# A change to a kernel

A Trainium2 kernel in Tile for eight cores. Each change is traced through the code before it is run; then its result is given, and at the end why.

## The inputs

From the reference program:

~~~python
D_MODEL = 2048
BATCH = 1
SEQ = 256
DEPTH = 2
HEAD_DIM = 64
N_MIX_HEADS = D_MODEL // HEAD_DIM
A_HEADS = N_MIX_HEADS // 4
A_KV_HEADS = A_HEADS // 4
B_HEADS = N_MIX_HEADS // 4
C_HEADS = N_MIX_HEADS - A_HEADS - B_HEADS
C_KV_HEADS = C_HEADS // 4
A_W = A_HEADS * HEAD_DIM
A_KV_W = A_KV_HEADS * HEAD_DIM
B_W = B_HEADS * HEAD_DIM
C_W = C_HEADS * HEAD_DIM
C_KV_W = C_KV_HEADS * HEAD_DIM
MIX_WIDTH = A_W + B_W + C_W
IN_SIZES = [A_W, A_KV_W, A_KV_W, B_W, B_W, B_W, C_W, C_KV_W, C_KV_W]
IN_WIDTH = sum(IN_SIZES)
IN_SPLITS = [int(v) for v in np.cumsum(IN_SIZES)[:-1]]
WINDOW = 128
A_BLOCK = 128
T5_BUCKETS = 32
T5_MAX_DIST = 128
GRID_W = 64
NA_ROWS_MAX = 8
NA_COLS = 16
NA_QCOLS = 16
C_BLOCK = 128
ROPE_THETA = 10000.0
D_FF = 4 * D_MODEL
EPS = 1e-6
MASK_VALUE = -1e30
kernel_name = "hymba_style_hybrid_encoder"
_drawn_inputs = setup_float32
def setup_float32(seed: int = 0) -> dict:
    key = jax.random.key(0)
    ks = jax.random.split(key, 16)
    f32 = jnp.float32
    def nrm(k, shape, scale):
        return jax.random.normal(k, shape, f32) * scale
    return {
        "x": nrm(ks[0], (BATCH, SEQ, D_MODEL), 1.0),
        "norm_mix": 1.0 + nrm(ks[1], (DEPTH, D_MODEL), 0.02),
        "w_in": nrm(ks[2], (DEPTH, D_MODEL, IN_WIDTH), D_MODEL ** -0.5),
        "a_sink": nrm(ks[3], (DEPTH, A_HEADS), 0.5),
        "t5_table": nrm(ks[4], (T5_BUCKETS, A_HEADS), 0.5),
        "b_rpb": nrm(ks[5], (DEPTH, B_HEADS, 2 * NA_ROWS_MAX - 1, 2 * NA_COLS - 1), 0.5),
        "c_q_gain": 1.0 + nrm(ks[6], (DEPTH, HEAD_DIM), 0.02),
        "c_k_gain": 1.0 + nrm(ks[7], (DEPTH, HEAD_DIM), 0.02),
        "out_gain_a": 1.0 + nrm(ks[8], (DEPTH, A_W), 0.02),
        "out_gain_b": 1.0 + nrm(ks[9], (DEPTH, B_W), 0.02),
        "out_gain_c": 1.0 + nrm(ks[10], (DEPTH, C_W), 0.02),
        "w_o": nrm(ks[11], (DEPTH, MIX_WIDTH, D_MODEL), MIX_WIDTH ** -0.5),
        "norm_mlp": 1.0 + nrm(ks[12], (DEPTH, D_MODEL), 0.02),
        "w_up": nrm(ks[13], (DEPTH, D_MODEL, D_FF), D_MODEL ** -0.5),
        "w_down": nrm(ks[14], (DEPTH, D_FF, D_MODEL), D_FF ** -0.5),
        "norm_final": 1.0 + nrm(ks[15], (D_MODEL,), 0.02),
    }
def setup_float32(seed=0):
    import zlib
    import numpy as np
    out = dict(_drawn_inputs(seed))
    spreads = {}
    factors = {'a_sink': 8.0,
     'c_q_gain': 5.568,
     'c_k_gain': 5.201,
     'out_gain_a': 6.288,
     'out_gain_b': 6.2,
     'out_gain_c': 4.218,
     'norm_mlp': 3.061,
     'norm_final': 2.754}
    for name, (base, spread) in spreads.items():
        noise = np.random.default_rng([zlib.crc32(name.encode()), seed]).standard_normal(out[name].shape)
        drawn = base * np.exp(spread * noise) if base else spread * noise
        out[name] = __import__('jax').numpy.asarray(drawn.astype(out[name].dtype))
    for name, factor in factors.items():
        out[name] = (out[name] * factor).astype(out[name].dtype)
    return out
def setup_inputs():
    return {k: jnp.asarray(v).astype(jnp.bfloat16) for k, v in setup_float32(0).items()}
~~~

## The kernel

This version passes the check below. Parts that the changes do not touch are left out, as marked.

~~~python
import math
import ml_dtypes
import numpy as np
import concourse.bass as bass
from concourse import mybir
BF = mybir.dt.bfloat16
F32 = mybir.dt.float32
ACT = mybir.ActivationFunctionType
ALU = mybir.AluOpType
AX = mybir.AxisListType
GROUPS = [list(range(8))]
ALL = ("core_a", "core_b", "hbm")
# ... lines 13 to 27 left out
def _constants():
    bf = ml_dtypes.bfloat16
    p = np.arange(128)
    ident = np.eye(128, dtype=np.float32)
    t = np.arange(256)
    r, c = t // 64, t % 64
# ... lines 34 to 40 stand in the diff
    large = 8 + (np.log(nf / np.float32(8)) / np.float32(math.log(16.0)) * np.float32(8)).astype(np.int32)
    large = np.minimum(large, 15)
    bucket = np.where(rel > 0, 16, 0) + np.where(n < 8, n, large)
    oh = np.zeros((33, 512), np.float32)
    oh[bucket, np.arange(512)] = 1.0
    oh[32] = np.where(n <= 128, 0.0, NEG)
    sels = []
    for h in range(2):
# ... lines 49 to 55 stand in the diff
    cos = np.concatenate([np.cos(ar), np.cos(ar), np.cos(ac), np.cos(ac)], 1)
    sin = np.concatenate([-np.sin(ar), np.sin(ar), -np.sin(ac), np.sin(ac)], 1)
    cs2 = np.stack([cos, sin], 1).reshape(2, 128, 2, 64).transpose(1, 0, 2, 3).reshape(128, 256)
    blk = (p[:, None] % 16 == p[None, :] % 16).astype(np.float32)
    return cbf, oh.astype(bf), cs2.astype(np.float32), np.concatenate(sels, 1).astype(bf), blk
def kernel(tc, ins, outs):
    nc = tc.nc
    V, S, G, PE = nc.vector, nc.scalar, nc.gpsimd, nc.tensor
# ... lines 64 to 79 left out
    with cp as C, wp as W, ap_ as A, pp as PS, order:
        def bank(shape, dt=F32, name="ps"):
            return PS.tile(shape, dt, name=name, tag="bank")
        def after(dma, prev):
            if prev is not None:
                tc.add_manual_dep(
                    dma.ins,
                    prev.ins.name,
                    mybir.DependencyInfo(mybir.DependencyClass.Sync, mybir.DependencyReason.DATA),
                    reason="load order",
                )
# ... lines 91 to 94 left out
        cb = C.tile([128, cbf_np.shape[1]], BF, name="cb")
        cf = C.tile([128, cf_np.shape[1]], F32, name="cf")
        oh = C.tile([33, 512], BF, name="oh")
# ... lines 98 to 101 left out
        t5c = C.tile([33, 1], BF, name="t5c")
        V.memset(t5c[:], 1.0)
        nc.scalar.dma_start(out=cb[:, 0:128], in_=cbf_d[:, 0:128])
        nc.scalar.dma_start(out=vec0[:], in_=ins["norm_mix"][0, :].rearrange("(a b) -> a b", b=128))
# ... lines 106 to 118 stand in the diff
        gd(out=cf[:], in_=cf_d[:, :])
# ... lines 120 to 127 stand in the diff
            return d
        def load_win(l, chunks, depth):
            w = W.tile([128, 16, 640], BF, name=f"win{l}", tag="win")
            pid = pid_sp
            k0 = 0
            for n in chunks:
                ks = slice(k0, k0 + n)
                src = win_d[l, k0 * 128 : (k0 + n) * 128, :].rearrange("(k p) c -> p k c", p=128)
# ... lines 136 to 145 left out
                for i, (d0, width, off) in enumerate(pieces):
                    eng, rank = engs[i % len(engs)]
                    bulk(w[:, ks, d0 : d0 + width], src[:, :, bass.ds(off(rank), width)], depth, eng)
            return w
        def load_wo(l):
            w = W.tile([128, 16, 256], BF, name=f"wo{l}", tag=f"wo{l}")
            src = ins["w_o"]
            bulk(w[0:64, 0:8, :], src[l, 0:512, :].rearrange("(r p) c -> p r c", p=64))
# ... lines 154 to 192 stand in the diff
        cosT = cf[:, 0:256].rearrange("p (t k d) -> p t k d", t=2, k=2)
        eps = C.tile([128, 1], F32, name="eps")
        V.memset(eps[:], EPS)
        identf = C.tile([128, 128], F32, name="identf")
        V.tensor_copy(identf[:], ident)
        def rsqrt(out, in_, scale):
            np_ = in_.shape[0]
            S.activation(out, in_, ACT.Ln, bias=eps[0:np_, :], scale=scale)
            S.activation(out, out, ACT.Exp, scale=-0.5)
        g0p = bank([128, 16], BF, "g0p")
# ... lines 203 to 249 stand in the diff
            ps = bank([128, 4, 256], BF, "xps")
            for tt in range(2):
                for k in range(4):
# ... lines 253 to 272 left out
        for tt in range(2):
            S.activation(junk[:], xt[tt][:], ACT.Square, accum_out=ss0[:, tt : tt + 1])
        rsqrt(rs0[:], ss0[:], 1.0 / 2048)
        er0 = A.tile([128, 2], F32, name="er0")
# ... lines 277 to 289 left out
            cg = C.tile([128, 2, 3, 64], F32, name=f"cg{l}", tag="cg")
# ... lines 291 to 303 left out
        gd(out=sink_b[:], in_=ins["a_sink"][:, :].rearrange("l o -> o l").to_broadcast([128, 2]))
        vec = C.tile([10, 128], BF, name="vec")
        gd(out=vec[0:2, 0:64], in_=ins["out_gain_a"][:, :])
        gd(out=vec[0:2, 64:128], in_=ins["out_gain_b"][:, :])
        gd(out=vec[2:4, :], in_=ins["out_gain_c"][:, :])
        gd(out=vec[4:8, :], in_=ins["norm_mlp"][:, :].rearrange("l (a b) -> (l a) b", b=128))
        gd(out=vec[8:10, :], in_=ins["norm_mix"][1, bass.ds(pid_g * 256, 256)].rearrange("(a b) -> a b", b=128))
        xo = A.tile([128, 2, 256], BF, name="xo")
# ... lines 312 to 314 left out
        V.tensor_scalar(nsink[:], sink_b[:], -1.0, None, op0=ALU.mult)
        bias_b_mask(0, V)
        class Layer:
            pass
# ... lines 319 to 325 stand in the diff
                        start=kt == 0,
                        stop=kt == 15 and (lo is None or h == 0),
                        skip_group_check=True,
                    )
                if lo is not None:
                    PE.matmul(
                        pq[1][:, 64:256],
                        lhsT=lo(kt),
                        rhs=rhs_w[:, kt, 384:576],
                        start=False,
# ... lines 336 to 379 stand in the diff
            for i in range(2):
                PE.transpose(tp[:, i, :], L.qk[tt][:, i, :], ident)
# ... lines 382 to 398 stand in the diff
                    skip_group_check=True,
                )
            qk_transpose_ab(L, 1)
            for qt in range(2):
                for j in range(2):
                    hs = slice(64 * j, 64 * j + 64)
                    PE.matmul(
                        sab[j][:, qt, :],
                        lhsT=L.qkT[hs, 0, qt * 128 : (qt + 1) * 128],
                        rhs=L.qkT[hs, 1, :],
                        start=False,
                        stop=True,
# ... lines 411 to 417 stand in the diff
                        lhsT=L.cT[:, j, qt * 128 : (qt + 1) * 128],
                        rhs=L.cT[:, 2, :],
                        start=j == 0,
                        stop=True,
                        skip_group_check=True,
                    )
            nma = [A.tile([128, 2], F32, name=f"nma{h}") for h in range(2)]
            nmc = [A.tile([128, 2], F32, name=f"nmc{qt}") for qt in range(2)]
            pr = [[A.tile([128, 256], BF, name=f"pr{h}{qt}") for qt in range(2)] for h in range(4)]
            sm = [A.tile([128, 4], F32, name=f"sm{qt}") for qt in range(2)]
# ... lines 428 to 432 left out
            pts = {}
            def expo(h, qt):
                src, m = (sab[h][:, qt, :], nma[h][:, qt : qt + 1]) if h < 2 else (
# ... lines 436 to 442 stand in the diff
                for u, (h, qt) in enumerate(units):
                    for kt in range(2):
                        PE.transpose(pt[:, u, kt, :], pr[h][qt][:, kt * 128 : (kt + 1) * 128], ident)
                t = A.tile([128, n, 2, 128], BF, name=f"pts{key}")
                V.tensor_copy(t[:], pt[:])
                for u, k in enumerate(units):
                    pts[k] = t[:, u]
# ... lines 450 to 471 left out
            def send(qt, c):
                mp = bank([128, 128], BF, "mps")
                PE.transpose(mp[:], mix[qt][:, 2 * c : 2 * c + 2, :].rearrange("p a b -> p (a b)"), ident)
                mt = A.tile([128, 128], BF, name=f"mt{qt}{c}")
                gain = gv[:, 2 * c + l : 2 * c + l + 1]
                if c == 0:
                    S.activation(mt[:], mp[:], ACT.Copy, scale=gain)
                else:
                    V.tensor_scalar(mt[:], mp[:], gain, None, op0=ALU.mult)
                gm = A.tile([128, 8, 128], BF, name=f"gm{qt}{c}")
                with tc.collective(replica_groups=GROUPS, shared_outs=[gm[:]], sems=1, stream=f"o{qt}{c}") as cc:
                    i0 = cc.remote_dma_broadcast_einops(
                        gm[:], mt[:], remote_sem=cc.sems[0], repeat="R p f -> S p R f"
                    )
                    cc.wait_inc(cc.sems[0], i0, acquire=[gm[:]])
                return gm
            def send_squares(qt):
                V.tensor_reduce(oss[qt][:], sqm[qt][:], axis=AX.X, op=ALU.add)
                gs = A.tile([128, 8, 4], F32, name=f"gs{qt}")
                with tc.collective(replica_groups=GROUPS, shared_outs=[gs[:]], sems=1, stream=f"s{qt}") as cc:
                    i1 = cc.remote_dma_broadcast_einops(
                        gs[:], oss[qt][:], remote_sem=cc.sems[0], repeat="R p f -> S p R f"
                    )
                    cc.wait_inc(cc.sems[0], i1, acquire=[gs[:]])
                return gs
# ... lines 497 to 517 stand in the diff
            ab0 = send(0, 0)
            expo(2, 1)
            weighted(0, 1)
            squares(0, 1)
            p_transpose("b1", [(1, 1)])
            c0 = send(0, 1)
            expo(3, 1)
            weighted(1, 0)
            squares(1, 0)
            s0 = send_squares(0)
            p_transpose("c1", [(2, 1), (3, 1)])
# ... lines 529 to 537 stand in the diff
            V.tensor_reduce(t4[:], gs[:].rearrange("p r c -> p c r"), axis=AX.X, op=ALU.add)
# ... lines 539 to 574 stand in the diff
            rs = A.tile([128, 1], F32, name=name)
            rsqrt(rs[:], st[:], 1.0 / 2048)
            if not with_er:
                return rs
            er = A.tile([128, 1], F32, name=f"er{name}")
# ... lines 580 to 582 left out
            def __init__(self, l, tt, gab, gc, gs):
                self.l, self.tt, self.gab, self.gc, self.gs = l, tt, gab, gc, gs
            def ab(self, rs=range(8)):
                w = wo[self.l]
                if rs.start == 0:
                    self.pab = [bank([128, 256], F32, f"pab{h}") for h in range(2)]
                for r in rs:
                    for h in range(2):
                        hs = slice(64 * h, 64 * h + 64)
                        PE.matmul(
                            self.pab[h][:], lhsT=self.gab[hs, r, :], rhs=w[hs, r, :], start=r == 0, stop=r == 7
                        )
# ... lines 595 to 607 left out
        class Up:
            def __init__(self, l, tt, gx):
                self.l, self.gx = l, gx
                self.u2 = A.tile([128, 8, 128], BF, name=f"u2_{tt}")
# ... lines 612 to 633 left out
            def bank(self, b):
                self.mm(b, range(4))
            def u2_mul(self, b, us):
                V.tensor_tensor(self.u2[:, 4 * b : 4 * b + 4, :], us[:], us[:], op=ALU.mult)
        class Down:
# ... lines 639 to 656 stand in the diff
        pqs = [[bank([128, 320], F32, f"qps{h}") for h in range(2)] for tt in range(2)]
        def lhs0(tt):
            return lambda kt: hT0[kt // 4][:, kt % 4, tt * 128 : (tt + 1) * 128]
        def low0(tt):
            return lambda kt: hTl[kt // 4][:, kt % 4, tt * 128 : (tt + 1) * 128]
# ... lines 662 to 707 stand in the diff
        for b in range(8):
            after(
                gd(
                    out=gfin[b * 16 : (b + 1) * 16, :],
                    in_=ins["norm_final"][b * 256 : (b + 1) * 256].unsqueeze(0).to_broadcast([16, 256]),
                ),
                gate,
            )
# ... lines 716 to 742 stand in the diff
            return r2
        ups[0].bank(1)
        r2s = [square(x_scale(gsxs[0], "rsx0"))]
        ups[1].bank(0)
        r2s.append(square(x_scale(gsxs[1], "rsx1")))
# ... lines 748 to 783 stand in the diff
            G.tensor_copy(xb[:], x[:, tt, :])
            xr = A.tile([128, 256], BF, name=f"xr{tt}")
            with tc.collective(replica_groups=GROUPS, shared_outs=[xr[:]], sems=1, stream=f"xr{tt}") as cc:
                i0 = cc.remote_dma_broadcast_einops(
                    xr[:], xb[:], remote_sem=cc.sems[0], rearrange="R (S i) f -> S (R i) f"
# ... lines 789 to 805 stand in the diff
                for h in range(2):
# ... lines 807 to 813 stand in the diff
                        skip_group_check=True,
                    )
        def finish_start(tt):
            y = bank([128, 256], F32, "yps")
            PE.matmul(y[:], lhsT=ident, rhs=xrs[tt][:], start=True, stop=False, skip_group_check=True)
            return y
        def finish(tt, y):
# ... lines 821 to 832 left out
            with tc.collective(
                replica_groups=GROUPS, shared_outs=[al[0][:], al[1][:]], sems=2, stream=f"f{tt}"
            ) as cc:
                inc = [
                    cc.remote_dma_broadcast_einops(
                        al[h][:],
                        fin[64 * h : 64 * h + 64, :],
                        remote_sem=cc.sems[h],
# ... lines 841 to 845 left out
                for h in range(2):
                    cc.wait_inc(cc.sems[h], inc[h], acquire=[al[h][:]])
# ... lines 848 to 851 left out
        r2s = [square(x_scale(gsxs[0], "rsx0"))]
        ups[1].bank(0)
        r2s.append(square(x_scale(gsxs[1], "rsx1")))
        ups[1].bank(1)
        u2 = [u.u2 for u in ups]
        parts = [A.tile([128, 2048], BF, name=f"part{tt}", tag=f"xt{tt}") for tt in range(2)]
# ... lines 858 to 874 stand in the diff
~~~

## The check

Each version is built for the chip and then run in the instruction-level simulator with its race detector on. The run must end, and the outputs must be finite and agree with the reference within bounds. A version can fail by a data race, a semaphore race, a deadlock, NaN or inf, wrong values, a read of memory that it has not written, or a refusal by the build. The simulator fills memory that was never written with NaN and refuses most reads of bytes that still belong to an earlier tile. Tile gives a tile its slot at its first write; tiles of one tag take their slots in the order in which the code first writes them, while other ready work may be reordered; a deadlock over slots is found when the kernel is built.

## Change 1, to the kernel above

~~~diff
--- before.py
+++ after.py
@@ -34,7 +34,7 @@
     cs = np.clip(c - 8, 0, 48)
     valid = (c[None, :] >= cs[:, None]) & (c[None, :] < cs[:, None] + 16)
     mask_b = np.where(valid, 0.0, NEG).astype(np.float32)
-    mask_b = mask_b.reshape(2, 128, 256).transpose(1, 0, 2).reshape(128, 512)
+    mask_b = mask_b.reshape(2, 128, 256)[:, ::-1].transpose(1, 0, 2).reshape(128, 512)
     rel = np.arange(512) - 255
     n = np.abs(rel)
     nf = np.maximum(n, 1).astype(np.float32)
@@ -49,7 +49,7 @@
         s = np.zeros((128, 32), np.float32)
         s[p, h * 16 + p % 16] = 1.0
         sels.append(s)
-    cbf = np.concatenate([ident, mask_b], 1).astype(bf)
+    cbf = np.concatenate([ident, ident[::-1], mask_b], 1).astype(bf)
     freqs = (10000.0 ** (-np.arange(0, 32, 2, dtype=np.float64) / 32)).astype(np.float32)
     ar = (r.astype(np.float32)[:, None] * freqs[None]).astype(np.float32)
     ac = (c.astype(np.float32)[:, None] * freqs[None]).astype(np.float32)
@@ -106,13 +106,13 @@
         nc.scalar.dma_start(out=t5c[0:32, :], in_=ins["t5_table"][:, :])
         nc.scalar.dma_start(out=oh[:], in_=oh_d[:, :])
         gd = nc.gpsimd.dma_start
-        urpb = [C.tile([64, 7, 128], BF, name=f"urpb{l}") for l in range(2)]
-        V.memset(urpb[0][:], 0.0)
-        def rpb_load(l, eng):
-            return eng.dma_start(
-                out=urpb[l][:, :, 48:79], in_=ins["b_rpb"][l, 0, 4:11, :].unsqueeze(0).to_broadcast([64, 7, 31])
+        rows = C.tile([1, 3, 512], BF, name="rows")
+        V.memset(rows[:, 1:3], 0.0)
+        for l in range(2):
+            gd(
+                out=rows[:, 1 + l, 48:496].rearrange("p (a b) -> p a b", b=64)[:, :, 0:31],
+                in_=ins["b_rpb"][l, 0, 4:11, :].unsqueeze(0),
             )
-        rpb_load(0, nc.gpsimd)
         gq_b = C.tile([128, 2, 2, 64], BF, name="gq_b")
         for i, nm in enumerate(("c_q_gain", "c_k_gain")):
             gd(out=gq_b[:, i, :, :], in_=ins[nm][:, :].unsqueeze(0).to_broadcast([128, 2, 64]))
@@ -120,8 +120,9 @@
         gd(out=cb[:, 128:], in_=cbf_d[:, 128:])
         win_d = ins["w_in"]
         throttle = []
-        def bulk(out, in_, depth=3, eng=None):
+        def bulk(out, in_, depth=3, eng=None, gate=None):
             d = (eng or nc.sync).dma_start(out=out, in_=in_)
+            after(d, gate)
             if len(throttle) >= depth:
                 after(d, throttle[-depth])
             throttle.append(d)
@@ -154,39 +155,42 @@
             bulk(w[64:128, 0:8, :], src[l, 512:1024, :].rearrange("(r p) c -> p r c", p=64))
             bulk(w[:, 8:16, :], src[l, 1024:2048, :].rearrange("(r p) c -> p r c", p=128))
             return w
-        def load_up(l):
-            ws = []
-            for q in range(4):
-                w = W.tile([128, 16, 256], BF, name=f"wup{l}{q}", tag=f"wup{q}")
+        def load_up(l, gate=None):
+            ws = wup[l] or [W.tile([128, 16, 256], BF, name=f"wup{l}{q}", tag=f"wup{q}") for q in range(4)]
+            wup[l] = ws
+            for q in range(4) if l == 0 else ((0, 1) if gate is None else (2, 3)):
+                w = ws[q]
                 for h in range(4):
                     bulk(
                         w[:, h * 4 : h * 4 + 4, :],
                         ins["w_up"][l, h * 512 : (h + 1) * 512, q * 256 : (q + 1) * 256].rearrange(
                             "(k p) c -> p k c", p=128
                         ),
-                    )
-                ws.append(w)
-            return ws
-        def load_dn(l):
-            ws = []
-            for j in range(4):
-                w = W.tile([128, 8, 512], BF, name=f"wdn{l}{j}", tag=f"wdn{j}")
+                        gate=gate,
+                    )
+                    gate = None
+        def load_dn(l, js, gate=None):
+            ws = wdn[l] or [W.tile([128, 8, 512], BF, name=f"wdn{l}{j}", tag=f"wdn{j}") for j in range(4)]
+            wdn[l] = ws
+            for j in js:
+                w = ws[j]
                 for h in range(4):
                     bulk(
                         w[:, h * 2 : h * 2 + 2, :],
                         ins["w_down"][l, h * 256 : (h + 1) * 256, j * 512 : (j + 1) * 512].rearrange(
                             "(k p) c -> p k c", p=128
                         ),
-                    )
-                ws.append(w)
-            return ws
-        win = [load_win(0, (3, 4, 4, 5), 8), None]
+                        gate=gate,
+                    )
+                    gate = None
+        win = [load_win(0, (3, 4, 4, 3, 2), 8), None]
         S.preload_act_table_set("natural_log_exp_and_others")
         wo = [load_wo(0), None]
-        wup = [load_up(0), None]
-        wdn = [load_dn(0), None]
+        wup, wdn = [None, None], [None, None]
+        load_up(0)
         ident = cb[:, 0:128]
-        mask_b = cb[:, 128:640]
+        flip = cb[:, 128:256]
+        mask_b = cb[:, 256:768]
         sel = C.tile([128, 64], BF, name="sel")
         sels = [sel[:, 0:32], sel[:, 32:64]]
         blk = C.tile([128, 128], F32, name="blk")
@@ -203,47 +207,29 @@
         PE.transpose(g0p[:], vec0[:], ident[0:16, 0:16])
         g0 = C.tile([128, 16], F32, name="g0")
         V.tensor_copy(g0[:], g0p[:])
-        t5b = C.tile([33, 128], BF, name="t5b")
-        V.tensor_copy(t5b[:], t5c[:].to_broadcast([33, 128]))
-        tps = bank([128, 512], F32, "t5ps")
-        PE.matmul(tps[:], lhsT=t5b[:], rhs=oh[:], start=True, stop=True)
-        t5w = C.tile([128, 512], BF, name="t5w")
-        V.tensor_copy(t5w[:], tps[:])
-        d5 = nc.dram_tensor("d5", [130 * 512], BF)
+        tps = bank([1, 512], F32, "t5ps")
+        PE.matmul(tps[:], lhsT=t5c[:], rhs=oh[:], start=True, stop=True)
+        V.tensor_copy(rows[:, 0], tps[:])
+        rows_d = nc.dram_tensor("rows_d", [3 * 512], BF)
         biasAB = [C.tile([128, 2, 2, 256], BF, name=f"bias{l}") for l in range(2)]
-        dBs = [nc.dram_tensor(f"dB{l}", [66 * 896], BF) for l in range(2)]
-        def bias_b_write(l, eng):
-            return eng.dma_start(
-                out=dBs[l][0 : 64 * 896].rearrange("(p f) -> p f", p=64),
-                in_=urpb[l][:].rearrange("p a b -> p (a b)"),
-            )
-        def bias_b_read(l, eng):
-            for qt in range(2):
-                for r2 in range(2):
-                    off = (3 - (2 * qt + r2)) * 128 + 63
-                    eng.dma_start(
-                        out=biasAB[l][r2 * 64 : r2 * 64 + 64, 1, qt, :].rearrange("p (a b) -> p a b", a=4),
-                        in_=dBs[l][off : off + 64 * 895]
-                        .rearrange("(p f) -> p f", p=64)[:, 0:512]
-                        .rearrange("p (a b) -> p a b", a=4)[:, :, 0:64],
-                    )
+        gd(out=rows_d[:].rearrange("(p a b) -> p a b", p=1, a=3), in_=rows[:])
+        def bias_read(l, eng):
+            return [
+                eng.dma_start(
+                    out=biasAB[l][:, :, qt, :],
+                    in_=bass.AP(rows_d[:].tensor, 128 - 128 * qt, [[1, 128], [512 * (1 + l), 2], [1, 256]]),
+                )
+                for qt in range(2)
+            ]
         def bias_b_mask(l, eng):
             bb = biasAB[l]
             eng.tensor_tensor(
                 bb[:, 1].rearrange("p a b -> p (a b)"), bb[:, 1].rearrange("p a b -> p (a b)"), mask_b, op=ALU.add
             )
-        bias_b_write(0, nc.gpsimd)
-        gd(out=d5[0 : 128 * 512].rearrange("(p f) -> p f", p=128), in_=t5w[:])
-        bias_b_read(0, nc.gpsimd)
-        for qt in range(2):
-            off = 255 - 128 * qt
-            gd(
-                out=biasAB[0][:, 0, qt, :],
-                in_=d5[off : off + 128 * 511].rearrange("(p f) -> p f", p=128)[:, 0:256],
-            )
+        bias_read(0, nc.gpsimd)
         rs0 = A.tile([128, 2], F32, name="rs0")
         ss0 = A.tile([128, 2], F32, name="ss0")
-        junk = A.tile([128, 2048], BF, name="junk", tag="rcv0")
+        junk = A.tile([128, 2048], BF, name="junk")
         hT0 = [A.tile([128, 4, 256], BF, name=f"hT0_{i}", tag=f"hT{i // 2}{i % 2}") for i in range(4)]
         hTl = [A.tile([128, 4, 256], BF, name=f"hTl{i}", tag=f"gx{i // 2}{i % 2}") for i in range(4)]
         for k4 in range(4):
@@ -319,7 +305,7 @@
         def qkv_mm(l, pq, lhs, kts, rhs_w, lo=None):
             for kt in kts:
                 for h in range(2):
-                    PE.matmul(
+                    mm = PE.matmul(
                         pq[h][:],
                         lhsT=lhs(kt),
                         rhs=rhs_w[:, kt, h * 320 : (h + 1) * 320],
@@ -336,44 +322,51 @@
                         stop=kt == 15,
                         skip_group_check=True,
                     )
+            return mm
         def qkv_new(l, wide):
             L = Layer()
             L.qkT = A.tile([128, 2, 256], BF, name="qkT")
             L.vt = A.tile([128, 2, 192], BF, name="vt")
             L.wide = wide
             L.cT = A.tile([64, 3, 256], F32 if wide else BF, name=f"cT{l}")
-            L.qk, L.qc = [None, None], [None, None]
+            L.qk, L.qc, L.rr = [None, None], [None, None], [None, None]
             return L
         def qkv_post(l, L, tt, pq, r, er):
             cg, sg = rope[l]
             vt = L.vt
             qk = A.tile([128, 2, 128], BF, name="qk", bufs=2)
-            raw = A.tile([128, 5, 64], F32, name="raw", bufs=2)
-            S.copy(raw[:].rearrange("p a b -> p (a b)"), pq[1][:])
-            V.tensor_scalar(qk[:, 0, :], pq[0][:, 0:128], r, 0.125, op0=ALU.mult, op1=ALU.mult)
-            V.tensor_scalar(qk[:, 1, :], pq[0][:, 128:256], r, None, op0=ALU.mult)
+            raw = A.tile([128, 3, 64], F32, name="raw", bufs=2)
             ssq = A.tile([128, 3], F32, name="ssq", bufs=2)
             sqj = A.tile([128, 3, 64], F32, name="sqj", tag="sqj", bufs=1)
-            for h in range(3):
-                S.activation(sqj[:, h, :], raw[:, 1 + h, :], ACT.Square, accum_out=ssq[:, h : h + 1])
-            G.tensor_scalar(vt[:, tt, 64:128], raw[:, 0, :], r, None, op0=ALU.mult)
-            G.tensor_scalar(vt[:, tt, 128:192], raw[:, 4, :], r, None, op0=ALU.mult)
+            rr = A.tile([128, 3], F32, name="rr", bufs=2)
+            def norm(hs):
+                for h in range(hs.start, hs.stop):
+                    S.activation(sqj[:, h, :], raw[:, h, :], ACT.Square, accum_out=ssq[:, h : h + 1])
+                S.activation(rr[:, hs], ssq[:, hs], ACT.Ln, bias=er, scale=1.0 / 64)
+                S.activation(rr[:, hs], rr[:, hs], ACT.Exp, scale=-0.5)
+            S.copy(raw[:].rearrange("p a b -> p (a b)"), pq[1][:, 64:256])
+            V.tensor_scalar(qk[:, 0, :], pq[0][:, 0:128], r, 0.125, op0=ALU.mult, op1=ALU.mult)
+            norm(slice(2, 3))
+            S.activation(qk[:, 1, :], pq[0][:, 128:256], ACT.Copy, scale=r)
+            G.tensor_scalar(vt[:, tt, 64:128], pq[1][:, 0:64], r, None, op0=ALU.mult)
+            G.tensor_scalar(vt[:, tt, 128:192], pq[1][:, 256:320], r, None, op0=ALU.mult)
             t1 = A.tile([128, 3, 64], F32, name="t1", bufs=2)
-            V.tensor_tensor(t1[:], raw[:, 1:4], cg[:, tt], op=ALU.mult)
+            V.tensor_tensor(t1[:], raw[:], cg[:, tt], op=ALU.mult)
             t2 = A.tile([128, 3, 64], F32, name="t2", tag="t2", bufs=2)
             t2v = t2[:].rearrange("p k (a h e) -> p (k a) h e", a=2, h=2)
-            rawv = raw[:, 1:4].rearrange("p k (a h e) -> p (k a) h e", a=2, h=2)
+            rawv = raw[:].rearrange("p k (a h e) -> p (k a) h e", a=2, h=2)
             sgv = sg[:, tt].rearrange("p k (a h e) -> p (k a) h e", a=2, h=2)
             for h in range(2):
                 V.tensor_tensor(t2v[:, :, h, :], rawv[:, :, 1 - h, :], sgv[:, :, h, :], op=ALU.mult)
-            V.tensor_tensor(t1[:], t1[:], t2[:], op=ALU.add)
-            V.tensor_scalar(vt[:, tt, 0:64], pq[0][:, 256:320], r, None, op0=ALU.mult)
-            rr = A.tile([128, 3], F32, name="rr", bufs=2)
-            S.activation(rr[:], ssq[:], ACT.Ln, bias=er, scale=1.0 / 64)
-            S.activation(rr[:], rr[:], ACT.Exp, scale=-0.5)
             qc = A.tile([128, 3, 64], F32 if L.wide else BF, name=f"qc{l}", tag="qc", bufs=2)
-            V.tensor_tensor(qc[:], t1[:], rr[:].unsqueeze(2).to_broadcast([128, 3, 64]), op=ALU.mult)
-            L.qk[tt], L.qc[tt] = qk, qc
+            V.tensor_tensor(t1[:, 2], t1[:, 2], t2[:, 2], op=ALU.add)
+            V.tensor_tensor(qc[:, 0:2], t1[:, 0:2], t2[:, 0:2], op=ALU.add)
+            V.tensor_scalar(qc[:, 2], t1[:, 2], rr[:, 2:3], None, op0=ALU.mult)
+            L.qk[tt], L.qc[tt], L.rr[tt] = qk, qc, rr
+            def rest():
+                norm(slice(0, 2))
+                S.activation(vt[:, tt, 0:64], pq[0][:, 256:320], ACT.Copy, scale=r)
+            return rest
         def qk_transpose_ab(L, tt):
             ts = slice(tt * 128, (tt + 1) * 128)
             tp = bank([128, 2, 128], BF, "tps")
@@ -382,17 +375,21 @@
             S.copy(L.qkT[:, :, ts], tp[:])
         def qk_transpose_c(L, tt):
             ts = slice(tt * 128, (tt + 1) * 128)
-            tp = bank([64, 3, 128], F32 if L.wide else BF, "tpc")
-            for i in range(3):
-                PE.transpose(tp[:, i, :], L.qc[tt][:, i, :], identf[:] if L.wide else ident)
-            S.copy(L.cT[:, :, ts], tp[:])
-        def attention(l, L):
+            tq = bank([64, 2, 128], F32 if L.wide else BF, "tpq")
+            tk = bank([64, 128], F32 if L.wide else BF, "tpk")
+            idn = identf[:] if L.wide else ident
+            for i in range(2):
+                PE.transpose(tq[:, i, :], L.qc[tt][:, i, :], idn)
+            PE.transpose(tk[:], L.qc[tt][:, 2, :], idn)
+            S.copy(L.cT[:, 0:2, ts], tq[:])
+            V.tensor_copy(L.cT[:, 2, ts], tk[:])
+        def attention(l, L, rest):
             sab = [bank([128, 2, 256], F32, f"sps{h}") for h in range(2)]
             sc = [bank([128, 2, 256], F32, f"scs{qt}") for qt in range(2)]
             for j in range(2):
                 PE.matmul(
                     sab[j][:].rearrange("p a b -> p (a b)"),
-                    lhsT=ident,
+                    lhsT=flip,
                     rhs=biasAB[l][:, j].rearrange("p a b -> p (a b)"),
                     start=True,
                     stop=False,
@@ -411,7 +408,8 @@
                         skip_group_check=True,
                     )
             qk_transpose_c(L, 1)
-            for qt in range(2):
+            rest()
+            def score_c(qt):
                 for j in range(2):
                     PE.matmul(
                         sc[qt][:, j, :],
@@ -436,7 +434,8 @@
                     sc[qt][:, h - 2, :],
                     nmc[qt][:, h - 2 : h - 1],
                 )
-                S.activation(pr[h][qt][:], src, ACT.Exp, bias=m, accum_out=sm[qt][:, h : h + 1])
+                scale = 1.0 if h < 2 else L.rr[qt][:, h - 2 : h - 1]
+                S.activation(pr[h][qt][:], src, ACT.Exp, bias=m, scale=scale, accum_out=sm[qt][:, h : h + 1])
             def p_transpose(key, units):
                 n = len(units)
                 pt = bank([128, n, 2, 128], BF, "ptps")
@@ -497,21 +496,26 @@
             def squares(qt, c):
                 m = mix[qt][:, 2 * c : 2 * c + 2, :]
                 G.tensor_tensor(sqm[qt][:, 2 * c : 2 * c + 2, :], m, m, op=ALU.mult)
+            def top_c(qt):
+                V.tensor_reduce(nmc[qt][:], sc[qt][:], axis=AX.X, op=ALU.max, negate=True)
+                V.tensor_tensor(nmc[qt][:], nmc[qt][:], L.rr[qt][:, 0:2], op=ALU.mult)
+            score_c(0)
             for h in range(2):
                 V.tensor_reduce(nma[h][:], sab[h][:], axis=AX.X, op=ALU.max, negate=True)
                 if h == 0:
                     V.tensor_scalar(nma[0][:], nma[0][:], nsink[:, l : l + 1], None, op0=ALU.min)
-            for qt in range(2):
-                V.tensor_reduce(nmc[qt][:], sc[qt][:], axis=AX.X, op=ALU.max, negate=True)
             expo(0, 0)
             expo(0, 1)
             expo(1, 0)
             S.activation(es[:], nma[0][:], ACT.Exp, bias=sink[:, l : l + 1])
+            top_c(0)
+            score_c(1)
+            p_transpose("a", [(0, 0), (0, 1)])
+            p_transpose("b0", [(1, 0)])
+            top_c(1)
             expo(2, 0)
             expo(3, 0)
             expo(1, 1)
-            p_transpose("a", [(0, 0), (0, 1)])
-            p_transpose("b0", [(1, 0)])
             weighted(0, 0)
             squares(0, 0)
             p_transpose("c0", [(2, 0), (3, 0)])
@@ -529,9 +533,12 @@
             ab1 = send(1, 0)
             weighted(1, 1)
             squares(1, 1)
+            m0 = MixOut(l, 0, ab0, c0, s0)
+            m0.ab(range(0, 4))
             c1 = send(1, 1)
             s1 = send_squares(1)
-            return [(ab0, c0, s0), (ab1, c1, s1)]
+            m0.ab(range(4, 8))
+            return [m0, MixOut(l, 1, ab1, c1, s1)]
         def o_scales(gs):
             t4 = A.tile([128, 4], F32, name="t4", bufs=2)
             r3 = A.tile([128, 3], F32, name="r3", bufs=2)
@@ -539,36 +546,45 @@
             V.tensor_scalar(t4[:, 2:3], t4[:, 2:3], t4[:, 3:4], 0.5, op0=ALU.add, op1=ALU.mult)
             rsqrt(r3[:], t4[:, 0:3], 1.0 / 512)
             return r3
-        def x_transpose(tt, gcol, hname):
-            hx = A.tile([128, 2, 128], BF, name=f"{hname}{tt}")
-            xp = [bank([128, 128], F32, f"xtp{ct}") for ct in range(2)]
-            for ct in range(2):
-                PE.transpose(xp[ct][:], x[:, tt, ct * 128 : (ct + 1) * 128], identf[:])
-            S.activation(hx[:, 0, :], xp[0][:], ACT.Copy, scale=gv[:, gcol : gcol + 1])
-            V.tensor_scalar(hx[:, 1, :], xp[1][:], gv[:, gcol + 1 : gcol + 2], None, op0=ALU.mult)
-            sx = A.tile([128, 1], F32, name="sx", bufs=2)
-            xj = A.tile([128, 256], F32, name="xj", tag="xj", bufs=1)
-            S.activation(xj[:], x[:, tt, :], ACT.Square, accum_out=sx[:])
-            return hx, sx
-        def spread(tt, hx_sx, gx, stream):
-            hx, sx = hx_sx
-            gsx = A.tile([128, 8], F32, name=f"gs{stream}")
-            with tc.collective(
-                replica_groups=GROUPS, shared_outs=[gx[0][:], gx[1][:], gsx[:]], sems=3, stream=stream
-            ) as cc:
-                inc = [
-                    cc.remote_dma_broadcast_einops(
-                        gx[ct][:], hx[:, ct, :], remote_sem=cc.sems[ct], repeat="R p f -> S p R f"
-                    )
-                    for ct in range(2)
-                ]
-                i1 = cc.remote_dma_broadcast_einops(
-                    gsx[:].unsqueeze(2), sx[:], remote_sem=cc.sems[2], repeat="R p f -> S p R f"
-                )
+        class Spread:
+            def __init__(self, tt, gcol, gx, stream):
+                self.tt, self.gcol, self.gx, self.stream = tt, gcol, gx, stream
+                self.hx = [A.tile([128, 128], BF, name=f"hx{stream}{ct}", tag=f"hx{tt}{ct}") for ct in range(2)]
+            def half(self, ct):
+                xp = bank([128, 128], F32, f"xtp{ct}")
+                PE.transpose(xp[:], x[:, self.tt, ct * 128 : (ct + 1) * 128], identf[:])
+                g = gv[:, self.gcol + ct : self.gcol + ct + 1]
+                if ct == 0:
+                    S.activation(self.hx[0][:], xp[:], ACT.Copy, scale=g)
+                else:
+                    V.tensor_scalar(self.hx[1][:], xp[:], g, None, op0=ALU.mult)
+            def send(self, ct):
+                with tc.collective(
+                    replica_groups=GROUPS, shared_outs=[self.gx[ct][:]], sems=1, stream=f"{self.stream}{ct}"
+                ) as cc:
+                    inc = cc.remote_dma_broadcast_einops(
+                        self.gx[ct][:], self.hx[ct][:], remote_sem=cc.sems[0], repeat="R p f -> S p R f"
+                    )
+                    cc.wait_inc(cc.sems[0], inc, acquire=[self.gx[ct][:]])
+            def squares(self):
+                sx = A.tile([128, 1], F32, name="sx", bufs=2)
+                xj = A.tile([128, 256], F32, name="xj", tag="xj", bufs=1)
+                S.activation(xj[:], x[:, self.tt, :], ACT.Square, accum_out=sx[:])
+                gsx = A.tile([128, 8], F32, name=f"gs{self.stream}")
+                with tc.collective(
+                    replica_groups=GROUPS, shared_outs=[gsx[:]], sems=1, stream=f"{self.stream}s"
+                ) as cc:
+                    inc = cc.remote_dma_broadcast_einops(
+                        gsx[:].unsqueeze(2), sx[:], remote_sem=cc.sems[0], repeat="R p f -> S p R f"
+                    )
+                    cc.wait_inc(cc.sems[0], inc, acquire=[gsx[:]])
+                return gsx
+            def all(self):
                 for ct in range(2):
-                    cc.wait_inc(cc.sems[ct], inc[ct], acquire=[gx[ct][:]])
-                cc.wait_inc(cc.sems[2], i1, acquire=[gsx[:]])
-            return gsx
+                    self.half(ct)
+                for ct in range(2):
+                    self.send(ct)
+                return self.squares()
         def x_scale(gsx, name, with_er=False):
             st = A.tile([128, 1], F32, name="st", bufs=2)
             V.tensor_reduce(st[:], gsx[:], axis=AX.X, op=ALU.add)
@@ -639,18 +655,34 @@
             def __init__(self, l, tt, j, u2, rs2, part):
                 self.l, self.tt, self.j, self.u2, self.rs2, self.part = l, tt, j, u2, rs2, part
             def mm(self, ffs):
+                j = self.j
                 if ffs.start == 0:
                     self.dp = bank([128, 512], F32, "dps")
                 for ff in ffs:
-                    PE.matmul(
-                        self.dp[:], lhsT=self.u2[:, ff, :], rhs=wdn[self.l][self.j][:, ff, :], start=ff == 0, stop=ff == 7
-                    )
+                    if self.l == 1:
+                        PE.matmul(
+                            self.dp[:], lhsT=self.u2[:, ff, :], rhs=wdn[1][j][:, ff, :], start=ff == 0, stop=ff == 7
+                        )
+                        continue
+                    for t in range(4):
+                        PE.matmul(
+                            self.dp[:, t * 128 : (t + 1) * 128],
+                            lhsT=self.u2[:, ff, :],
+                            rhs=wdn[0][t][:, ff, :].rearrange("p (s c) -> p s c", s=2)[:, :, j * 64 : j * 64 + 64],
+                            start=ff == 0 and t == 0,
+                            stop=ff == 7,
+                            skip_group_check=True,
+                        )
                 if ffs.stop == 8:
-                    o = self.part[:, self.j * 512 : (self.j + 1) * 512]
-                    if self.j % 2:
-                        V.tensor_scalar(o, self.dp[:], self.rs2[:], None, op0=ALU.mult)
+                    if self.l == 1:
+                        o, i = self.part[:, j * 512 : (j + 1) * 512], self.dp[:]
                     else:
-                        S.activation(o, self.dp[:], ACT.Copy, scale=self.rs2[:])
+                        o = self.part[:].rearrange("p (h s e c) -> p h s e c", h=2, s=8, e=2)[:, j // 2, :, j % 2, :]
+                        i = self.dp[:].rearrange("p (s c) -> p s c", s=8)
+                    if j % 2:
+                        V.tensor_scalar(o, i, self.rs2[:], None, op0=ALU.mult)
+                    else:
+                        S.activation(o, i, ACT.Copy, scale=self.rs2[:])
         def down(*a):
             Down(*a).mm(range(8))
         L = qkv_new(0, True)
@@ -662,46 +694,45 @@
         for kt in range(11):
             for tt in range(2):
                 qkv_mm(0, pqs[tt], lhs0(tt), [kt], win[0], low0(tt))
-        for tt in range(2):
-            qkv_mm(0, pqs[tt], lhs0(tt), range(11, 16), win[0], low0(tt))
-            qkv_post(0, L, tt, pqs[tt], rs0[:, tt : tt + 1], er0[:, tt : tt + 1])
+        rests = []
+        qkv_mm(0, pqs[0], lhs0(0), range(11, 16), win[0], low0(0))
+        rests.append(qkv_post(0, L, 0, pqs[0], rs0[:, 0:1], er0[:, 0:1]))
+        rests[0]()
+        qkv_mm(0, pqs[1], lhs0(1), range(11, 15), win[0], low0(1))
         vps = bank([128, 10], BF, "vps")
         PE.transpose(vps[:], vec[:], ident[0:10, 0:10])
+        gv = C.tile([128, 10], F32, name="gv")
         qk_transpose_ab(L, 0)
+        V.tensor_copy(gv[:], vps[:])
+        qkv_mm(0, pqs[1], lhs0(1), range(15, 16), win[0], low0(1))
+        rests.append(qkv_post(0, L, 1, pqs[1], rs0[:, 1:2], er0[:, 1:2]))
         qk_transpose_c(L, 0)
-        gv = C.tile([128, 10], F32, name="gv")
         x = A.tile([128, 2, 256], F32, name="x")
-        V.tensor_copy(gv[:], vps[:])
         gd(out=xo[:], in_=x_d[0, :, bass.ds(pid_g * 256, 256)].rearrange("(t p) c -> p t c", p=128))
-        res = attention(0, L)
-        V.tensor_copy(x[:], xo[:])
+        G.tensor_copy(x[:], xo[:])
+        res = attention(0, L, rests[1])
         def mixes(l, gcol):
-            m = [MixOut(l, tt, *res[tt]) for tt in range(2)]
+            m = res
             gxs = [[A.tile([128, 8, 128], BF, name=f"gx{tt}{ct}", tag=f"gx{tt}{ct}") for ct in range(2)] for tt in range(2)]
-            m[0].ab()
             m[0].add_ab()
             m[0].c()
             m[1].ab(range(0, 3))
-            hx0 = x_transpose(0, gcol, "hx")
+            g0x = Spread(0, gcol, gxs[0], "x0").all()
             m[1].ab(range(3, 8))
-            g0x = spread(0, hx0, gxs[0], "x0")
             m[1].add_ab()
             m[1].c()
             ups = [Up(l, tt, gxs[tt]) for tt in range(2)]
             ups[0].mm(0, range(0, 1))
-            hx1 = x_transpose(1, gcol, "hx")
-            g1x = spread(1, hx1, gxs[1], "x1")
+            g1x = Spread(1, gcol, gxs[1], "x1").all()
             ups[0].mm(0, range(1, 4))
             return ups, [g0x, g1x]
         ups, gsxs = mixes(0, 4)
-        V.memset(urpb[1][:], 0.0)
         gate = ups[0].last
-        win[1] = load_win(1, (16,), 3)
+        load_dn(0, range(4), gate)
+        win[1] = load_win(1, (8, 8), 3)
         wo[1] = load_wo(1)
-        after(rpb_load(1, nc.gpsimd), gate)
-        bias_b_write(1, nc.gpsimd)
-        bias_b_read(1, nc.gpsimd)
-        after(G.tensor_copy(biasAB[1][:, 0], biasAB[0][:, 0]), gate)
+        for d in bias_read(1, nc.gpsimd):
+            after(d, gate)
         after(gd(out=sel[:], in_=sel_d[:, :]), gate)
         after(gd(out=blk[:], in_=blk_d[:, :]), gate)
         gfin = C.tile([128, 256], BF, name="gfin")
@@ -716,27 +747,23 @@
         bias_b_mask(1, G)
         rope[1] = rope_tables(1, gate)
         hT1 = [[A.tile([128, 8, 128], BF, name=f"hT1_{tt}{ct}", tag=f"hT{tt}{ct}") for ct in range(2)] for tt in range(2)]
-        rcvs = []
-        def exchange0(tt, part):
-            rcv = A.tile([128, 8, 256], BF, name=f"rcv{tt}", tag=f"rcv{tt}")
-            with tc.collective(replica_groups=GROUPS, shared_outs=[rcv[:]], sems=1, stream=f"rs{tt}") as cc:
+        rcvs = [[A.tile([128, 8, 128], BF, name=f"rcv{tt}{h}", tag=f"rcv{tt}{h}") for h in range(2)] for tt in range(2)]
+        def exchange0(tt, h):
+            rcv = rcvs[tt][h]
+            with tc.collective(replica_groups=GROUPS, shared_outs=[rcv[:]], sems=1, stream=f"t{tt}{h}") as cc:
                 i0 = cc.remote_dma_broadcast_einops(
                     rcv[:],
-                    part[:].rearrange("p (s c) -> p s c", s=8),
+                    parts[tt][:, h * 1024 : (h + 1) * 1024].rearrange("p (s c) -> p s c", s=8),
                     remote_sem=cc.sems[0],
                     rearrange="R p S c -> S p R c",
                 )
                 cc.wait_inc(cc.sems[0], i0, acquire=[rcv[:]])
-            rcvs.append(rcv)
-        gs1 = []
-        def reduce0(tt, between=None):
-            yp = bank([128, 256], F32, "yxp")
+        def reduce0(tt, h):
+            yp = bank([128, 128], F32, "yxp")
             for r in range(8):
-                PE.matmul(yp[:], lhsT=ident, rhs=rcvs[tt][:, r, :], start=r == 0, stop=r == 7)
-            V.tensor_tensor(x[:, tt, :], x[:, tt, :], yp[:], op=ALU.add)
-            if between is not None:
-                between()
-            gs1.append(spread(tt, x_transpose(tt, 8, "hxb"), hT1[tt], f"h{tt}"))
+                PE.matmul(yp[:], lhsT=ident, rhs=rcvs[tt][h][:, r, :], start=r == 0, stop=r == 7)
+            xs = x[:, tt, h * 128 : (h + 1) * 128]
+            V.tensor_tensor(xs, xs, yp[:], op=ALU.add)
         def square(rs):
             r2 = A.tile([128, 1], F32, name="r2", bufs=2)
             V.tensor_tensor(r2[:], rs[:], rs[:], op=ALU.mult)
@@ -748,36 +775,60 @@
         ups[1].bank(1)
         u2 = [u.u2 for u in ups]
         parts = [A.tile([128, 2048], BF, name=f"part{tt}", tag=f"xt{tt}") for tt in range(2)]
-        wup[1] = load_up(1)
+        load_up(1)
         for j in range(4):
             down(0, 0, j, u2[0], r2s[0], parts[0])
-        exchange0(0, parts[0])
-        for j in range(2):
-            down(0, 1, j, u2[1], r2s[1], parts[1])
-        d2 = Down(0, 1, 2, u2[1], r2s[1], parts[1])
-        reduce0(0, lambda: d2.mm(range(0, 4)))
-        d2.mm(range(4, 8))
-        down(0, 1, 3, u2[1], r2s[1], parts[1])
-        wdn[1] = load_dn(1)
-        exchange0(1, parts[1])
+            if j % 2:
+                exchange0(0, j // 2)
+        sp = [Spread(tt, 8, hT1[tt], f"h{tt}") for tt in range(2)]
+        d1 = [Down(0, 1, j, u2[1], r2s[1], parts[1]) for j in range(4)]
+        d1[0].mm(range(8))
+        reduce0(0, 0)
+        d1[1].mm(range(4))
+        sp[0].half(0)
+        sp[0].send(0)
+        d1[1].mm(range(4, 8))
+        exchange0(1, 0)
+        reduce0(0, 1)
+        d1[2].mm(range(4))
+        sp[0].half(1)
+        sp[0].send(1)
+        gs1 = [sp[0].squares()]
+        d1[2].mm(range(4, 8))
+        d1[3].mm(range(4))
+        reduce0(1, 0)
+        d1[3].mm(range(4, 8))
+        exchange0(1, 1)
         L = qkv_new(1, False)
         def lhs1(tt):
             return lambda kt: hT1[tt][kt % 2][:, kt // 2, :]
         pq = [bank([128, 320], F32, f"qps{h}") for h in range(2)]
         kts = [*range(0, 16, 2), *range(1, 16, 2)]
-        qkv_mm(1, pq, lhs1(0), kts[:10], win[1])
+        qkv_mm(1, pq, lhs1(0), kts[:2], win[1])
+        sp[1].half(0)
+        sp[1].send(0)
+        qkv_mm(1, pq, lhs1(0), kts[2:10], win[1])
         rs1 = [x_scale(gs1[0], "rsh0", True)]
-        reduce0(1, lambda: qkv_mm(1, pq, lhs1(0), kts[10:13], win[1]))
+        reduce0(1, 1)
+        qkv_mm(1, pq, lhs1(0), kts[10:13], win[1])
+        sp[1].half(1)
+        sp[1].send(1)
+        gs1.append(sp[1].squares())
         qkv_mm(1, pq, lhs1(0), kts[13:], win[1])
-        qkv_post(1, L, 0, pq, rs1[0][0][:], rs1[0][1][:])
+        rest = qkv_post(1, L, 0, pq, rs1[0][0][:], rs1[0][1][:])
+        rest()
+        pq = [bank([128, 320], F32, f"qps{h}") for h in range(2)]
+        mm = qkv_mm(1, pq, lhs1(1), kts[:6], win[1])
+        load_up(1, mm)
+        load_dn(1, (0, 1))
         qk_transpose_ab(L, 0)
         qk_transpose_c(L, 0)
-        pq = [bank([128, 320], F32, f"qps{h}") for h in range(2)]
-        qkv_mm(1, pq, lhs1(1), kts, win[1])
+        qkv_mm(1, pq, lhs1(1), kts[6:], win[1])
         rs1.append(x_scale(gs1[1], "rsh1", True))
-        qkv_post(1, L, 1, pq, rs1[1][0][:], rs1[1][1][:])
-        res = attention(1, L)
+        rest = qkv_post(1, L, 1, pq, rs1[1][0][:], rs1[1][1][:])
+        res = attention(1, L, rest)
         ups, gsxs = mixes(1, 6)
+        load_dn(1, (2, 3), ups[0].last)
         xrs = []
         for tt in range(2):
             xb = A.tile([128, 256], BF, name=f"xb{tt}")
@@ -789,17 +840,19 @@
                 )
                 cc.wait_inc(cc.sems[0], i0, acquire=[xr[:]])
             xrs.append(xr)
-        rcvf = [A.tile([128, 2, 1024], BF, name=f"rcvf{tt}", tag=f"rcv{tt}") for tt in range(2)]
-        def exchange1(tt, part, h):
-            rcv = rcvf[tt]
-            with tc.collective(replica_groups=GROUPS, shared_outs=[rcv[:, h]], sems=1, stream=f"t{tt}{h}") as cc:
+        rcvf = [A.tile([128, 4, 512], BF, name=f"rcvf{tt}", tag=f"rcvf{tt}") for tt in range(2)]
+        def exchange1(tt, js):
+            rcv = rcvf[tt][:, js].rearrange("p a b -> p (a b)")
+            with tc.collective(
+                replica_groups=GROUPS, shared_outs=[rcv], sems=1, stream=f"t{tt}{js.start}"
+            ) as cc:
                 i0 = cc.remote_dma_broadcast_einops(
-                    rcv[:, h],
-                    part[:, h * 1024 : (h + 1) * 1024],
+                    rcv,
+                    parts[tt][:, js.start * 512 : js.stop * 512],
                     remote_sem=cc.sems[0],
                     rearrange="R (S i) f -> S (R i) f",
                 )
-                cc.wait_inc(cc.sems[0], i0, acquire=[rcv[:, h]])
+                cc.wait_inc(cc.sems[0], i0, acquire=[rcv])
         def finish_mm(tt, y, hs):
             for j in hs:
                 js = slice(32 * j, 32 * j + 32)
@@ -807,7 +860,7 @@
                     PE.matmul(
                         y[js, :],
                         lhsT=sels[h],
-                        rhs=rcvf[tt][:, j // 2, (j % 2) * 512 + h * 256 : (j % 2) * 512 + h * 256 + 256],
+                        rhs=rcvf[tt][:, j, h * 256 : h * 256 + 256],
                         start=False,
                         stop=h == 1,
                         tile_position=(0, 32 * j),
@@ -858,17 +911,27 @@
         for j in range(4):
             down(1, 0, j, u2[0], r2s[0], parts[0])
             if j % 2:
-                exchange1(0, parts[0], j // 2)
-        for j in range(4):
-            down(1, 1, j, u2[1], r2s[1], parts[1])
-            if j % 2:
-                exchange1(1, parts[1], j // 2)
-            if j == 1:
-                y0 = finish_start(0)
-                finish_mm(0, y0, range(4))
-            if j == 2:
-                finish(0, y0)
+                exchange1(0, slice(j - 1, j + 1))
+        down(1, 1, 0, u2[1], r2s[1], parts[1])
+        down(1, 1, 1, u2[1], r2s[1], parts[1])
+        exchange1(1, slice(0, 2))
+        y0 = finish_start(0)
+        finish_mm(0, y0, range(4))
+        down(1, 1, 2, u2[1], r2s[1], parts[1])
+        exchange1(1, slice(2, 3))
+        finish(0, y0)
+        for h in range(2):
+            dp = bank([128, 256], F32, "dps")
+            for ff in range(8):
+                PE.matmul(
+                    dp[:], lhsT=u2[1][:, ff, :], rhs=wdn[1][3][:, ff, h * 256 : h * 256 + 256], start=ff == 0, stop=ff == 7
+                )
+            o = parts[1][:, 1536 + h * 256 : 1792 + h * 256]
+            if h == 0:
+                S.activation(o, dp[:], ACT.Copy, scale=r2s[1][:])
+            else:
+                V.tensor_scalar(o, dp[:], r2s[1][:], None, op0=ALU.mult)
+        exchange1(1, slice(3, 4))
         y1 = finish_start(1)
-        finish_mm(1, y1, (0, 1))
-        finish_mm(1, y1, (2, 3))
+        finish_mm(1, y1, range(4))
         finish(1, y1)
~~~

### Trace

1. Hunks in order.
- Constants: `mask_b` is reversed over partitions; `cbf` gains `ident[::-1]`, so it has 768 columns.
- `urpb` is replaced by `rows` [1, 3, 512] with two gpsimd loads.
- `bulk` gains `gate`; `load_up` and `load_dn` become partial loaders with tags `wup{q}` and `wdn{j}`; `load_win(0)` uses chunks 3, 4, 4, 3, 2.
- The bias goes through `rows_d` and one overlapping access pattern; `junk` leaves tag `rcv0`.
- `qkv_mm` returns `mm`, the last matmul of its `h` loop. `qkv_post` uses `raw` [128, 3, 64], moves the q scale into `rr`, and gives GpSimd new operands.
- `qk_transpose_c` uses two banks; `attention` takes `rest`, `flip`, `score_c` and `top_c`.
- `Spread` replaces `x_transpose` and `spread`, with one semaphore per stream.
- `Down` in layer 0 takes interleaved columns; the exchanges are halved; the tail is split.

2. Bias of the t5 row. The old read is flat `255 - 128*qt + 511*p + k`, which in a 512-wide row is index 255 − 128qt − p + k. The new read starts at 128 − 128qt and adds p' + k. The matmul with `lhsT=flip` puts stored row p' = 127 − p on output p, giving 255 − 128qt − p + k. The indices agree; for qt = 0 the largest is 128 + 127 + 255 = 510, inside the row.

3. Bias of the b rows. Data stand at `48 + 64*i + c`, c from 0 to 30. For query row R = 2qt + r2, column p, key (a, b), the new index is 64(3 − R + a) + 63 + b − p, so i = 3 − R + a and c = 15 + b − p. That is what the old tile gave at column 48 + c. Could a column outside 0..30 bring in a neighbouring row's value? Yes, but `valid` admits only |b − p| ≤ 15, and the reversed mask adds NEG elsewhere. For l = 1 the last element read is 128 + 127 + 1024 + 255 = 1534, below 1536.

4. Is `rows` complete before `gd(out=rows_d[:]..., in_=rows[:])`? `V.memset(rows[:, 1:3], 0.0)` covers rows 1 and 2, the two loads follow, and `V.tensor_copy(rows[:, 0], tps[:])` fills row 0 from a [1, 512] product of `t5c` [33, 1] and `oh` [33, 512]. Every byte has a writer ahead of the store.

5. Loaders. `load_up(0)` loads q = 0..3. `load_up(1)` creates four tiles and writes 0 and 1, after the layer 0 banks; `load_up(1, mm)` writes 2 and 3. `load_dn(0, range(4), gate)` precedes every layer 0 `Down`; `load_dn(1, (0, 1))` and `(2, 3)` follow those and precede the layer 1 downs. Can a gate wait on a later load? `mm` needs `win[1]`, queued earlier; layer 1's `ups[0].last` needs `wup[1]`, queued before its dependent loads. No cycle shows in the printed order.

6. `qkv_post`, operand by operand. `S.copy(raw..., pq[1][:, 64:256])` is 192 columns into 3 × 64, legal for ScalarE. `V.tensor_scalar(qk[:, 0, :], pq[0][:, 0:128], ...)` reads one PSUM input on VectorE, legal. `S.activation(qk[:, 1, :], pq[0][:, 128:256], ACT.Copy, scale=r)` is also legal.

7. The next two lines are `G.tensor_scalar(vt[:, tt, 64:128], pq[1][:, 0:64], r, None, op0=ALU.mult)` and the same with `pq[1][:, 256:320]`. Which memory holds `pq[1]`? Layer 0 passes `pqs[tt]`, built by `bank([128, 320], F32, ...)`, which is `PS.tile(..., tag="bank")`; `PE.matmul(pq[h][:], ...)` writes it. The pool's declaration is left out, but TensorE can write only PSUM, as the Trainium skill's PSUM page says, so the tile is in PSUM. `G` is `nc.gpsimd` by `V, S, G, PE = nc.vector, nc.scalar, nc.gpsimd, nc.tensor`.

8. Could the engine be switched? The call is on `nc.gpsimd`, not on an engine-agnostic form, so it stays there. Before the change both lines read `raw[:, 0, :]` and `raw[:, 4, :]`, SBUF copies made by `S.copy` of all 320 columns. The new `raw` has lost those two slices, and the GpSimd operand now names the bank itself. The Trainium skill's PSUM page says that GpSimd has no PSUM port and that the back end's verifier rejects any GpSimd operation with a PSUM operand. These lines run unconditionally, first for `qkv_post(0, L, 0, ...)`.

9. Remaining arithmetic of the attention. `qc[:, 0:2]` holds unscaled q; `scale=L.rr[qt][:, h - 2 : h - 1]` restores it in `expo`, and `top_c` multiplies the negated maximum by the same positive `rr`. `rest()` runs before `score_c` and `top_c`, so `rr[:, 0:2]` has its writer. Among the other GpSimd operands introduced or kept, `G.tensor_copy(x[:], xo[:])` and `squares` use SBUF tiles; `bias_b_mask(1, G)` uses `biasAB` and `cb`, SBUF too.

10. Layer 0 `Down`. For j and t, the right operand takes from each 256-column group s of `wdn[0][t]` columns j·64..j·64+63: 128 columns into bank columns t·128. The first `start` is only at ff = 0, t = 0; it clears the bank's bits, so t = 1..3 overwrite at ff = 0 and accumulate from ff = 1. The output view places (s, c) at half j // 2, slot s, e = j % 2, so destination s receives 128 columns per half. `exchange0` after j = 1 and 3 sends half 0 and half 1, and `reduce0` adds into `x[:, tt, h*128:...]`. The widths agree.

11. `Spread` and the tail. Within a layer each `send` has its own stream and one semaphore with one wait. `exchange1(1, slice(2, 3))` sends 512 columns into `rcvf[1][:, 2:3]`, and `slice(3, 4)` sends the split last block; `finish_mm(1, y1, range(4))` comes after both. `rcvs`, `hT1` and `parts` are assigned before their calls.

12. Weighing. The bias rewrite, the loaders and the exchanges close on printed lines. Step 7 does not: two GpSimd instructions take a PSUM source on every path. Compilation meets this before any execution, so a refusal by the build is the expected first failure.

Verdict before the run: the build refuses it (chance of passing: 3 in 100).

### Result

The version was refused by the build.

~~~text
ValueError: I-435 (InstTensorScalarPtr): ins[0], tensor 'qps1_340', is in PSUM, which the Pool engine (nc.gpsimd) cannot read or write, and the compiler refuses it. Issue this instruction on nc.vector or nc.scalar, or give it a tensor in SBUF
~~~

## Trying a fix

Steps 7 and 8 found this fault. The message's `ins[0]` of I-435, tensor 'qps1_340', is `pq[1]`, read by `G.tensor_scalar` into `vt`. Both such lines need an engine with a PSUM port; `nc.vector` keeps the direct read and the smaller `raw`.

~~~diff
--- before.py
+++ after.py
@@ -349,6 +349,6 @@
             norm(slice(2, 3))
             S.activation(qk[:, 1, :], pq[0][:, 128:256], ACT.Copy, scale=r)
-            G.tensor_scalar(vt[:, tt, 64:128], pq[1][:, 0:64], r, None, op0=ALU.mult)
-            G.tensor_scalar(vt[:, tt, 128:192], pq[1][:, 256:320], r, None, op0=ALU.mult)
+            V.tensor_scalar(vt[:, tt, 64:128], pq[1][:, 0:64], r, None, op0=ALU.mult)
+            V.tensor_scalar(vt[:, tt, 128:192], pq[1][:, 256:320], r, None, op0=ALU.mult)
             t1 = A.tile([128, 3, 64], F32, name="t1", bufs=2)
             V.tensor_tensor(t1[:], raw[:], cg[:, tt], op=ALU.mult)
~~~

Each patched instruction has one PSUM tensor input and an SBUF output, which VectorE may handle, and `r` is a per-partition scalar as in the `qk` line. No tile, bank or byte is added. The refusal ended the build, so a slot deadlock, an SBUF overflow or a race in the rewritten exchanges could still have been hidden; the other printed GpSimd operands are in SBUF. Chance of passing: 85 in 100.

The patched version was refused by the build.

~~~text
ValueError: Not enough space for pool "acts" with 97.625 kb per partition, max_allocated=0 in MemoryType.SB. There was 90.6875 kb per partition left
Pool allocated at kernel.py:80
~~~

### A second try, on top of the first

The first fault is gone; a space fault that it hid now shows. Pool "acts" needs 97.625 kb per partition, 90.6875 are left: 6.9375 too many. Before the change tag `rcv{tt}` served `junk`, the layer 0 receive tile and `rcvf`, 4 KiB for each `tt`. Now `rcvs` takes four 2 KiB tags `rcv{tt}{h}`, again 8 KiB, while `rcvf` got its own tags `rcvf{tt}`, another 8, and `junk` another 4. A repair has to free at least 6.9375. `junk` alone gives 4; `rcvf` gives 8, leaving 89.625. `rcvs` is last read by `reduce0`, before layer 1's exchanges, so `rcvf` is cut into halves on tags `rcv{tt}{h}`; every `js` slice lies within one half, and the old sharing returns.

~~~diff
--- before.py
+++ after.py
@@ -841,7 +841,8 @@
                 cc.wait_inc(cc.sems[0], i0, acquire=[xr[:]])
             xrs.append(xr)
-        rcvf = [A.tile([128, 4, 512], BF, name=f"rcvf{tt}", tag=f"rcvf{tt}") for tt in range(2)]
+        rcvf = [[A.tile([128, 2, 512], BF, name=f"rcvf{tt}{h}", tag=f"rcv{tt}{h}") for h in range(2)] for tt in range(2)]
         def exchange1(tt, js):
-            rcv = rcvf[tt][:, js].rearrange("p a b -> p (a b)")
+            a = js.start % 2
+            rcv = rcvf[tt][js.start // 2][:, a : a + js.stop - js.start].rearrange("p a b -> p (a b)")
             with tc.collective(
                 replica_groups=GROUPS, shared_outs=[rcv], sems=1, stream=f"t{tt}{js.start}"
@@ -861,5 +862,5 @@
                         y[js, :],
                         lhsT=sels[h],
-                        rhs=rcvf[tt][:, j, h * 256 : h * 256 + 256],
+                        rhs=rcvf[tt][j // 2][:, j % 2, h * 256 : h * 256 + 256],
                         start=False,
                         stop=h == 1,
~~~

Dropping two 4 KiB tags brings the pool to 89.625 kb against 90.6875. Each half is 2 × 512 bf16, 2 KiB, the size of its `rcvs` tile, so the shared slots do not grow. `slice(2, 3)` and `slice(3, 4)` fill blocks 0 and 1 of half 1, which `finish_mm` reads by `j % 2`. The new risk is remote reuse of the slots, as `rcv{tt}` had before. Faults met only at run time may remain hidden. Chance of passing: 80 in 100.

The patched version passed the check.

The run confirms both cures for the check: VectorE reads the bank, and the pool fits; it was not run on a chip. `junk` shared only `rcv0`, not a tag "for each `tt`". That "acts" is pool `A` is inferred, since the pools' declarations are left out. `rcvf` gives up its own slots, and GpSimd the two products. ScalarE could take them instead. The first patch was built alone and met the space refusal; the second was never tried without the first.

## Why change 1 failed

The rule comes from the build and the Trainium skill's PSUM page alike: GpSimd can neither read nor write PSUM. Before the change, the SBUF copy in `raw`, which held all 320 columns, kept the two products clear of it. `nc.gpsimd` is named explicitly, so nothing moves the work elsewhere.

The first refusal hid a second fault, of space. Tiles of one tag share slots, and each new tag adds its own to the pool. The change gave both `junk` and `rcvf` tags apart from the receive tiles of layer 0, although those tiles are dead before layer 1's exchanges begin. The pool's total then passed what was left of a partition.

On a chip. The build refuses this version, so no program exists and nothing reaches a chip.

The trace in hindsight. Steps 7 and 8 decided the first refusal and hold. Step 7 infers PSUM because the pool's declaration is left out; the build settles that. Step 1 notes that `junk` leaves tag `rcv0`, but no step adds up the pool, and the space fault shows only once the first is mended. Step 5's "No cycle shows in the printed order" is borne out for the check by the patched version, which keeps those loaders and gates unchanged. Steps 2, 3 and 10 recount correctly: 510, 1534 and 128 columns per t.

To carry over. When a change drops an SBUF staging copy of a matmul result, look at every reader redirected to the bank: one issued on `nc.gpsimd` is refused, and it must either move to the Vector or Scalar engine or keep an operand in SBUF. When it renames tags, add up the pool again: tiles that no longer share a tag each take their own slot.
